# Splitting the first attention head's rotary step between GpSimd (queries) and VectorE (keys), with a new key semaphore and an earlier key doubling

A Trainium2 kernel in raw Bass, reviewed for correctness before it was run.

## The reference

~~~python
import math
import jax, jax.numpy as jnp
from jax import lax
import numpy as np
D_MODEL = 1024
BATCH = 1
SEQ = 1024
DEPTH = 1
M_HEADS = 4
M_QK_DIM = 128
M_V_DIM = 256
M_QK = M_HEADS * M_QK_DIM
M_WIDTH = M_HEADS * M_V_DIM
M_CHUNK = 64
CONV_WIDTH = 4
A_HEADS = 8
A_HEAD_DIM = 64
A_V_DIM = 2 * A_HEAD_DIM
A_QK = A_HEADS * 2 * A_HEAD_DIM
A_WIDTH = A_HEADS * A_V_DIM
Q_BLOCK = 128
ROPE_THETA = 500000.0
ROPE_DIMS = A_HEAD_DIM // 4
EPS = 1e-6
SPLIT_SIZES = (2 * M_QK, M_WIDTH, 4 * M_HEADS, M_WIDTH, M_WIDTH, A_QK, A_QK, A_WIDTH, A_WIDTH, 2 * D_MODEL)
IN_COLS = sum(SPLIT_SIZES)
kernel_name = "hybrid_mlstm_diffattn_gated_block"
def _rmsnorm(x, g):
    xf = x.astype(jnp.float32)
    y = xf * lax.rsqrt(jnp.mean(xf * xf, axis=-1, keepdims=True) + EPS)
    return (y * g.astype(jnp.float32)).astype(x.dtype)
def _rope_partial(x):
    S = x.shape[-2]
    half = ROPE_DIMS // 2
    inv = ROPE_THETA ** (-jnp.arange(0, ROPE_DIMS, 2, dtype=jnp.float32) / ROPE_DIMS)
    ang = jnp.arange(S, dtype=jnp.float32)[:, None] * inv[None, :]
    cos, sin = jnp.cos(ang), jnp.sin(ang)
    xf = x.astype(jnp.float32)
    x1, x2, rest = xf[..., :half], xf[..., half:ROPE_DIMS], xf[..., ROPE_DIMS:]
    out = jnp.concatenate([x1 * cos - x2 * sin, x2 * cos + x1 * sin, rest], axis=-1)
    return out.astype(x.dtype)
def _centred_dwconv(x, w, b):
    C = x.shape[-1]
    left = CONV_WIDTH // 2
    y = lax.conv_general_dilated(x, w[:, None, :].astype(x.dtype), window_strides=(1,),
                                 padding=[(left, CONV_WIDTH - 1 - left)],
                                 dimension_numbers=('NWC', 'WIO', 'NWC'), feature_group_count=C)
    return y + b.astype(x.dtype)
def _mlstm_chunkwise(q, k, v, i_pre, log_f):
    N, H, S, dk = q.shape
    dv = v.shape[-1]
    L = M_CHUNK
    nc = S // L
    f32 = jnp.float32
    q = q.astype(f32) * (dk ** -0.5)
    def chunk(t):
        return jnp.moveaxis(t.astype(f32).reshape(t.shape[:2] + (nc, L) + t.shape[3:]), 2, 0)
    qc, kc, vc, ic = chunk(q), chunk(k), chunk(v), chunk(i_pre)
    ac = jnp.cumsum(chunk(log_f), axis=-1)
    causal = jnp.tril(jnp.ones((L, L), dtype=bool))
    def body(carry, xs):
        C, n, m = carry
        qb, kb, vb, ib, ab = xs
        D = ab[..., :, None] - ab[..., None, :] + ib[..., None, :]
        D = jnp.where(causal, D, -jnp.inf)
        inter = ab + m[..., None]
        mj = jnp.maximum(inter, jnp.max(D, axis=-1))
        w_inter = jnp.exp(inter - mj)
        s = jnp.einsum('nhjd,nhsd->nhjs', qb, kb) * jnp.exp(D - mj[..., None])
        num = w_inter[..., None] * jnp.einsum('nhjd,nhde->nhje', qb, C) + jnp.einsum('nhjs,nhse->nhje', s, vb)
        den = w_inter * jnp.einsum('nhjd,nhd->nhj', qb, n) + jnp.sum(s, axis=-1)
        h = num / jnp.maximum(jnp.abs(den), jnp.exp(-mj))[..., None]
        A = ab[..., -1]
        g = A[..., None] - ab + ib
        m_new = jnp.maximum(A + m, jnp.max(g, axis=-1))
        wk = jnp.exp(g - m_new[..., None])
        decay = jnp.exp(A + m - m_new)
        C_new = decay[..., None, None] * C + jnp.einsum('nhs,nhsd,nhse->nhde', wk, kb, vb)
        n_new = decay[..., None] * n + jnp.einsum('nhs,nhsd->nhd', wk, kb)
        return (C_new, n_new, m_new), h
    init = (jnp.zeros((N, H, dk, dv), f32), jnp.zeros((N, H, dk), f32), jnp.zeros((N, H), f32))
    _, hs = lax.scan(body, init, (qc, kc, vc, ic, ac))
    return jnp.moveaxis(hs, 0, 2).reshape(N, H, S, dv)
def _diff_attention(q, k, v, lam):
    B, H, _, S, dh = q.shape
    nb = S // Q_BLOCK
    scale = dh ** -0.5
    qb = jnp.moveaxis(q.reshape(B, H, 2, nb, Q_BLOCK, dh), 3, 0)
    def block(qblk):
        s = jnp.einsum('bhcqd,bhckd->bhcqk', qblk, k).astype(jnp.float32) * scale
        p = jax.nn.softmax(s, axis=-1)
        a = p[:, :, 0] - lam * p[:, :, 1]
        return jnp.einsum('bhqk,bhke->bhqe', a, v.astype(jnp.float32))
    out = lax.map(block, qb)
    return jnp.moveaxis(out, 0, 2).reshape(B, H, S, 2 * dh).astype(v.dtype)
def _layer(x, layer_idx, pre_g, w_in, conv_w, conv_b, gate_b, m_norm_g, lambda_qk, a_norm_g,
           w_branch_m, w_branch_a, b_merge, w_out, post_g):
    B, S, _ = x.shape
    xn = _rmsnorm(x, pre_g)
    proj = xn @ w_in
    cuts = [int(c) for c in np.cumsum(SPLIT_SIZES)[:-1]]
    m_qk, m_v, m_g, m_o, m_z, a_q, a_k, a_v, a_z, g_merge = jnp.split(proj, cuts, axis=-1)
    m_qk = jax.nn.silu(_centred_dwconv(m_qk, conv_w, conv_b))
    mq, mk = jnp.split(m_qk, 2, axis=-1)
    mq = mq.reshape(B, S, M_HEADS, M_QK_DIM).transpose(0, 2, 1, 3)
    mk = mk.reshape(B, S, M_HEADS, M_QK_DIM).transpose(0, 2, 1, 3)
    mv = m_v.reshape(B, S, M_HEADS, M_V_DIM).transpose(0, 2, 1, 3)
    gates = (m_g.reshape(B, S, 4, M_HEADS) + gate_b).astype(jnp.float32).transpose(2, 0, 3, 1)
    i_fw, f_fw, i_bw, f_bw = gates[0], gates[1], gates[2], gates[3]
    q2 = jnp.concatenate([mq, jnp.flip(mq, 2)], axis=0)
    k2 = jnp.concatenate([mk, jnp.flip(mk, 2)], axis=0)
    v2 = jnp.concatenate([mv, jnp.flip(mv, 2)], axis=0)
    i2 = jnp.concatenate([i_fw, jnp.flip(i_bw, -1)], axis=0)
    lf2 = jax.nn.log_sigmoid(jnp.concatenate([f_fw, jnp.flip(f_bw, -1)], axis=0))
    h2 = _mlstm_chunkwise(q2, k2, v2, i2, lf2)
    h = h2[:B] + jnp.flip(h2[B:], 2)
    h = _rmsnorm(h.transpose(0, 2, 1, 3), m_norm_g.reshape(M_HEADS, M_V_DIM)).astype(x.dtype)
    h_a = jax.nn.sigmoid(m_o) * h.reshape(B, S, M_WIDTH) * jax.nn.silu(m_z)
    aq = _rope_partial(a_q.reshape(B, S, A_HEADS, 2, A_HEAD_DIM).transpose(0, 2, 3, 1, 4))
    ak = _rope_partial(a_k.reshape(B, S, A_HEADS, 2, A_HEAD_DIM).transpose(0, 2, 3, 1, 4))
    av = a_v.reshape(B, S, A_HEADS, A_V_DIM).transpose(0, 2, 1, 3)
    lam_init = 0.8 - 0.6 * math.exp(-0.3 * layer_idx)
    lq = lambda_qk.astype(jnp.float32)
    lam = jnp.exp(jnp.sum(lq[0] * lq[1])) - jnp.exp(jnp.sum(lq[2] * lq[3])) + lam_init
    o = _diff_attention(aq, ak, av, lam)
    o = _rmsnorm(o, a_norm_g).astype(jnp.float32) * (1.0 - lam_init)
    o = o.astype(x.dtype).transpose(0, 2, 1, 3).reshape(B, S, A_WIDTH)
    h_b = o * jax.nn.silu(a_z)
    g = jax.nn.sigmoid(g_merge + b_merge)
    g_a, g_b = jnp.split(g, 2, axis=-1)
    y = g_a * (h_a @ w_branch_m) + g_b * (h_b @ w_branch_a)
    out = y @ w_out
    return x + _rmsnorm(out, post_g)
def setup_inputs(seed: int = 0) -> dict:
    key = jax.random.key(seed)
    ks = jax.random.split(key, 16)
    f32 = jnp.float32
    nrm = lambda k, shp, s: (jax.random.normal(k, shp, f32) * s)
    x = nrm(ks[0], (BATCH, SEQ, D_MODEL), 1.0)
    pre_norm_g = 1.0 + nrm(ks[1], (DEPTH, D_MODEL), 0.02)
    w_in = nrm(ks[2], (DEPTH, D_MODEL, IN_COLS), D_MODEL ** -0.5)
    conv_w = nrm(ks[3], (DEPTH, CONV_WIDTH, 2 * M_QK), CONV_WIDTH ** -0.5)
    conv_b = nrm(ks[4], (DEPTH, 2 * M_QK), 0.02)
    f_base = jnp.linspace(3.0, 6.0, M_HEADS, dtype=f32)
    zero = jnp.zeros((M_HEADS,), f32)
    gate_base = jnp.stack([zero, f_base, zero, f_base])[None]
    gate_b = gate_base + nrm(ks[5], (DEPTH, 4, M_HEADS), 0.1)
    m_norm_g = 1.0 + nrm(ks[6], (DEPTH, M_WIDTH), 0.02)
    lambda_qk = nrm(ks[7], (DEPTH, 4, A_HEAD_DIM), 0.1)
    a_norm_g = 1.0 + nrm(ks[8], (DEPTH, A_V_DIM), 0.02)
    w_branch_m = nrm(ks[9], (DEPTH, M_WIDTH, D_MODEL), M_WIDTH ** -0.5)
    w_branch_a = nrm(ks[10], (DEPTH, A_WIDTH, D_MODEL), A_WIDTH ** -0.5)
    b_merge = nrm(ks[11], (DEPTH, 2 * D_MODEL), 0.02)
    w_out = nrm(ks[12], (DEPTH, D_MODEL, D_MODEL), D_MODEL ** -0.5)
    post_norm_g = 1.0 + nrm(ks[13], (DEPTH, D_MODEL), 0.02)
    return {"x": x, "pre_norm_g": pre_norm_g, "w_in": w_in, "conv_w": conv_w, "conv_b": conv_b,
            "gate_b": gate_b, "m_norm_g": m_norm_g, "lambda_qk": lambda_qk, "a_norm_g": a_norm_g,
            "w_branch_m": w_branch_m, "w_branch_a": w_branch_a, "b_merge": b_merge, "w_out": w_out,
            "post_norm_g": post_norm_g}
def reference(x, pre_norm_g, w_in, conv_w, conv_b, gate_b, m_norm_g, lambda_qk, a_norm_g,
              w_branch_m, w_branch_a, b_merge, w_out, post_norm_g):
    for l in range(DEPTH):
        x = _layer(x, l, pre_norm_g[l], w_in[l], conv_w[l], conv_b[l], gate_b[l], m_norm_g[l],
                   lambda_qk[l], a_norm_g[l], w_branch_m[l], w_branch_a[l], b_merge[l], w_out[l],
                   post_norm_g[l])
    return x
_drawn_inputs = setup_inputs
def setup_inputs(seed=0):
    import zlib
    import numpy as np
    out = dict(_drawn_inputs(seed))
    spreads = {}
    factors = {'conv_b': 7.969, 'm_norm_g': 7.125, 'a_norm_g': 4.69, 'b_merge': 8.0, 'post_norm_g': 3.88}
    for name, (base, spread) in spreads.items():
        noise = np.random.default_rng([zlib.crc32(name.encode()), seed]).standard_normal(out[name].shape)
        drawn = base * np.exp(spread * noise) if base else spread * noise
        out[name] = __import__('jax').numpy.asarray(drawn.astype(out[name].dtype))
    for name, factor in factors.items():
        out[name] = (out[name] * factor).astype(out[name].dtype)
    return out
~~~

## The kernel before

This version passed the check below.

Parts that the change does not touch are left out, as marked.

~~~python
import math
from contextlib import ExitStack
import numpy as np
import concourse.bass as bass
from concourse import mybir
P = 128
D = 1024
S = 1024
KT = D // P
ST = S // P
HALF = 512
MH, MQK, MV = 4, 128, 256
NC = S // P
AH, AD, AV = 8, 64, 128
CONV = 4
THETA, ROPE = 500000.0, AD // 4
EPS = 1e-6
LAM_INIT = 0.8 - 0.6 * math.exp(-0.3 * 0)
MASKED = -1e30
SPLITS = (2 * MH * MQK, MH * MV, 4 * MH, MH * MV, MH * MV, 2 * AH * AD, 2 * AH * AD, AH * AV, AH * AV, 2 * D)
C_MQK, C_MV, C_MG, C_MO, C_MZ, C_AQ, C_AK, C_AV, C_AZ, C_GM, IN_COLS = (
    int(c) for c in np.cumsum((0,) + SPLITS))
G_M = 8
G_A = G_M + 8 * MH
G_GL = G_A + 4 * (AH - 1)
G_G = G_GL + 4
G_FA = G_G + 8
G_FB = G_FA + KT
G_O = G_FB + KT
G_END = G_O + KT
F32 = mybir.dt.float32
F32R = mybir.dt.float32r
ALU = mybir.AluOpType
ACT = mybir.ActivationFunctionType
AX_X = mybir.AxisListType.X
PASSES = ((0, 0), (0, 1), (1, 0))
K_ID, K_REV, K_MASK, K_COS, K_SIN = 0, P, 2 * P, 4 * P, 4 * P + S
K_END = 4 * P + 2 * S
Q_M, Q_B, Q_WINTER, Q_EMJ, Q_WK = range(5)
ROWS = 32 + MH
V_CW, V_CB, V_MG = 0, CONV * 2 * MH, (CONV + 1) * 2 * MH
V_BM, V_AG, V_PG = V_MG + KT, V_MG + 3 * KT, V_MG + 3 * KT + 1
V_ROWS = V_PG + KT
PREP_DVE = ("wg_zero", "wg_hi", "wg_lo", "ident_r", "mask_r", "vecs", "conv0", "again", "bmerge", "post_g", "pick",
# ... lines 45 to 47 left out
PREP_ACT = ("lam_exp", "exp_f", "ln_f", "decay", "w_inter", "emj", "w_k")
N_SMALL = 14
def prep_dve_at(name):
    return PREP_DVE.index(name) + 1
def prep_act_at(name):
    return PREP_ACT.index(name) + 1
def is_zero(h):
    return isinstance(h, int) and h == 0
def round_of(q, i):
    return 1 + i if q == 0 else 2 + 2 * q + i
V_ROUND = (0, 3)
V_AT, K_AT = 5, 7
# ... lines 60 to 64 left out
def hybrid_block(nc, x, pre_norm_g, w_in, conv_w, conv_b, gate_b, m_norm_g, lambda_qk, a_norm_g,
                 w_branch_m, w_branch_a, b_merge, w_out, post_norm_g, consts, out):
    ctx = ExitStack()
    with ctx:
        def sb(name, shape, dt=F32, at=ctx):
            return at.enter_context(nc.sbuf_tensor(name, shape, dt))
        def sem(name):
            return ctx.enter_context(nc.semaphore(name))
        def signal(name, per_head=1, base=0):
            return Signal(sem(name), per_head, base)
        spill_m = nc.dram_tensor("spill_m", [2, KT, P, S], F32, kind="Internal").ap()
        spill_a = nc.dram_tensor("spill_a", [2, KT, P, S], F32, kind="Internal").ap()
        spill_g = nc.dram_tensor("spill_g", [2 * KT, P, S], F32, kind="Internal").ap()
# ... lines 78 to 193 left out
        ys, orow = hT, ya
        outT = [qkf[:, 0], qkf[:, 1]]
        sqT = [fw[:], fb[:]]
        ps = ctx.enter_context(nc.psum_tensor("ps", [P, 8, HALF], F32))
        x_loaded = [sem(f"x_loaded{i}") for i in range(4)]
        first_loaded = sem("first_loaded")
        small_loaded = sem("small_loaded")
        rope_loaded = sem("rope_loaded")
        raw_loaded = [sem(f"raw_loaded{i}") for i in range(2)]
        spilled_m = [sem(f"spilled_m{i}") for i in range(2)]
# ... lines 204 to 236 left out
        num_done = signal("num_done", 8)
        den_chain = signal("den_chain", 24)
        h_done = signal("h_done", 8)
        state_done = signal("state_done", 7)
        chi_done = signal("chi_done", 7)
        clo_done = signal("clo_done", 7)
        gate_dve = signal("gate_dve", 12)
        gate_act = signal("gate_act", 10)
        conv_dve = signal("conv_dve", 14)
        conv_act = signal("conv_act", 6)
        qk_hi = signal("qk_hi", 2)
        qk_lo = signal("qk_lo", 2)
        tr_done = signal("tr_done", 10, 6)
        tr_read = signal("tr_read", 10, 6)
        tr_hi = signal("tr_hi", 4)
        hsp_hi = signal("hsp_hi", 4)
        hsplit_done = signal("hsplit_done", 4)
        hs_act = signal("hs_act", 3)
        hs_done = signal("hs_done", 1)
        shuf_done = sem("shuf_done")
        rope_done = sem("rope_done")
        a_qk_hi = signal("a_qk_hi", 4)
        k_doubled = sem("k_doubled")
        a_qk_lo = signal("a_qk_lo", 4)
        a_score = signal("a_score", 16)
        a_max = signal("a_max", 16)
        a_exp = signal("a_exp", 16)
        a_mix = signal("a_mix", 32)
        a_tr = signal("a_tr", 18)
        a_tr_hi = signal("a_tr_hi", 18)
        a_tr_read = signal("a_tr_read", 18)
        a_pv = signal("a_pv", 4)
        a_of = signal("a_of", 4)
        a_osq = signal("a_osq", 4)
        a_ss = signal("a_ss", 4)
        a_rs = signal("a_rs", 8)
        a_ost = signal("a_ost", 8)
        a_ohi = signal("a_ohi", 4)
        a_olo = signal("a_olo", 4)
        a_gate_dve = signal("a_gate_dve", 3)
        a_gate_act = signal("a_gate_act", 3)
        bias_set = sem("bias_set")
        f_abs = sem("f_abs")
# ... lines 280 to 295 left out
        def _(sp):
            def load_weights(base, per_head, h, j, src, col0):
                assert per_head % 2 == 0
                g, b = tile_no(base, per_head, h, j)
                if not (isinstance(g, int) and g < 2):
                    sp.wait_ge(w_split, 2 * g - 2)
                    if not isinstance(g, int):
                        sp.sem_inc(step_begun, 1)
                sp.dma_start(raw[b][:], src[:, :, bass.ds(col0, P)]).then_inc(raw_loaded[b], 16)
            for t in range(4):
# ... lines 306 to 334 left out
            for e in range(2):
                load_weights(0, 0, 0, 6 + e, w_in_v, C_MV + e * P)
            sp.dma_start(cos[:], consts[:, K_COS:K_COS + S]).then_inc(rope_loaded, 16)
            sp.dma_start(sin[:], consts[:, K_SIN:K_SIN + S]).then_inc(rope_loaded, 16)
            def m_head(h, last):
                for e in range(2):
                    load_weights(G_M, 8, h, 2 * e, w_in_v, C_MO + e * P + h * MV)
                    load_weights(G_M, 8, h, 2 * e + 1, w_in_v, C_MZ + e * P + h * MV)
                if not last:
                    load_weights(G_M, 8, h, 4, w_in_v, C_MQK + MQK + h * MQK)
                    load_weights(G_M, 8, h, 5, w_in_v, C_MQK + (MH + 1) * MQK + h * MQK)
                    load_weights(G_M, 8, h, 6, w_in_v, C_MV + MV + h * MV)
                    load_weights(G_M, 8, h, 7, w_in_v, C_MV + MV + P + h * MV)
                else:
                    for j, c in enumerate((C_AQ, C_AK, C_AV, C_AZ)):
                        load_weights(G_M, 8, h, 4 + j, w_in_v, c)
            with sp.Fori(0, MH - 1) as h:
                m_head(h, False)
            m_head(MH - 1, True)
            def store_a(h, n):
                sp.wait_ge(a_olo.sem, a_olo.after(h, n))
                sp.dma_start(spill_a[:, bass.ds(h, 1), :, 2 * n * P:2 * (n + 1) * P].rearrange(
                    "i one p s -> p i (one s)"), osp[:].bitcast(F32)).then_inc(spilled_a, 16)
            def double_keys(hh):
                own = (slice(0, AD), slice(AD, P))
                for c in range(2):
                    sp.wait_ge(a_qk_lo.sem, a_qk_lo.after(hh, c))
                    sp.dma_start(ks[own[1 - c], c].bitcast(F32), ks[own[c], c].bitcast(F32)).then_inc(k_doubled, 16)
            def a_tiles(h, first):
                for j, c in enumerate((C_AQ, C_AK, C_AV, C_AZ)):
                    load_weights(G_A, 4, h, j, w_in_v, c + P + h * P)
                    if j == 2:
                        double_keys(h)
                    if not first:
                        store_a(h - 1, j)
            a_tiles(0, True)
            with sp.Fori(1, AH - 1) as h:
                a_tiles(h, False)
            for i in range(4):
                load_weights(G_GL, 0, 0, i, w_in_v, C_GM + (4 + i) * P)
                if i == 2:
                    double_keys(AH - 1)
                store_a(AH - 2, i)
            for j in range(2):
                load_weights(G_G, 0, 0, j, w_in_v, C_GM + (8 + j) * P)
                store_a(AH - 1, j)
            for j in range(2, 4):
                store_a(AH - 1, j)
            for i in range(2):
                sp.wait_ge(spilled_m[i], 16 + 16 * 2 * MH)
            sp.wait_ge(spilled_a, 16 + 16 * 4 * AH)
            def load_h(n, k):
                dst, spill = ((hT, spill_m), (xs, spill_a))[n]
# ... lines 388 to 395 left out
            def load_gate(i, par):
                sp.dma_start(qkf[:, par], spill_g[bass.ds(i, 1)].rearrange("one p s -> (one p) s")) \
                    .then_inc(g_loaded[par], 16)
            def branch(n, base, weights, first):
                with sp.Fori(first, KT // 2) as c:
                    for j in range(2):
                        load_weights(base, 2, c, j, weights, 2 * P * c + j * P)
# ... lines 403 to 432 left out
        def _(pool):
            def split_weights(base, per_head, h, j):
                g, b = tile_no(base, per_head, h, j)
                pool.wait_ge(raw_loaded[b], 16 * ((per_head // 2) * h + ((base + j) // 2 + 1)))
                if not (isinstance(g, int) and g < 2):
                    pool.wait_ge(proj_done, 2 * g - 2)
                pool.tensor_tensor(wsp[b][:, 0], raw[b][:], ones[:, 0:1].unsqueeze(2).to_broadcast([P, KT, P]),
                                   ALU.mult).then_inc(w_split, 1)
                pool.wait_ge(w_split, 2 * g + 1)
                pool.tensor_tensor(wsp[b][:, 1], raw[b][:], wsp[b][:, 0].bitcast(F32),
                                   ALU.subtract).then_inc(w_split, 1)
            def rope(hh, n):
                for half in range(2):
                    cols = slice(half * HALF, (half + 1) * HALF)
                    turn = 4 * hh + (n + half)
                    pool.wait_ge(shuf_done, turn + 1)
                    own, other = qkf[:, n // 2, cols], (rawa, rawb)[n // 2][:, cols]
                    pool.tensor_tensor(own, own, cos[:, cols], ALU.mult).then_inc(rope_done, 1)
                    pool.tensor_tensor(other, other, sin[:, cols], ALU.mult).then_inc(rope_done, 1)
                    pool.wait_ge(rope_done, 3 * turn + 2)
                    pool.tensor_tensor(own, own, other, ALU.add).then_inc(rope_done, 1)
            def with_rope(base, per_head, h, j, hh):
                split_weights(base, per_head, h, j)
                split_weights(base, per_head, h, j + 1)
                split_weights(base, per_head, h, j + 2)
                rope(hh, 0)
                split_weights(base, per_head, h, j + 3)
                rope(hh, 2)
            pool.wait_ge(consts_set, 2)
            for j in range(G_M):
                split_weights(0, 0, 0, j)
            pool.wait_ge(rope_loaded, 16 * 2)
            with pool.Fori(0, MH - 1) as h:
                for j in range(8):
                    split_weights(G_M, 8, h, j)
            for j in range(4):
                split_weights(G_M, 8, MH - 1, j)
            with_rope(G_M, 8, MH - 1, 4, 0)
            with pool.Fori(0, AH - 1) as h:
                with_rope(G_A, 4, h, 0, h + 1)
            with pool.Fori(0, (G_END - G_GL) // 2) as c:
                for j in range(2):
                    split_weights(G_GL, 2, c, j)
        @block.tensor
        def _(pe):
            def proj_half(base, per_head, h, j, half, moving=xs, amid=None, amid_at=KT // 2):
                g, b = tile_no(base, per_head, h, j)
                if half == 0:
                    pe.wait_ge(w_split, 2 * g + 2)
                if not is_zero(g):
                    pe.wait_ge(proj_read, 2 * g + half - 1)
                cols = slice(half * HALF, (half + 1) * HALF)
                for k in range(KT):
                    if amid is not None and k == amid_at:
                        amid()
                    for n, (wl, xl) in enumerate(PASSES):
                        mm = pe.matmul(ps[:, half, :], wsp[b][:, wl, k, :], moving[:, xl, k, cols],
                                       start=(k == 0 and n == 0), stop=(k == KT - 1 and n == 2))
                mm.then_inc(proj_done, 1)
# ... lines 492 to 539 left out
            pe.matmul(ps[:, 7, 0:NC * 5 * MH], rev[:], colrev[:].rearrange("p c q m -> p (c q m)"),
                      start=True, stop=True).then_inc(prep_pe, 1)
            def tr_round(h, k, srcs, first=False):
                bank = (7, 2)[k % 2]
                if not first:
                    pe.wait_ge(tr_read.sem, tr_read.after(h, k) - 2)
                for q, src in enumerate(srcs):
                    mm = pe.transpose(ps[:, bank, q * P:(q + 1) * P], src, ident[:])
                mm.then_inc(tr_done.sem, 1)
            def k_rounds(h):
                pe.wait_ge(conv_dve.sem, conv_dve.after(h + 1, 13))
                for i in range(2):
                    tr_round(h, 6 + i, [qkf[:, 1, c * P:(c + 1) * P] for c in range(4 * i, 4 * i + 4)])
            def v_rounds(h, e, first=False):
                g, _ = tile_no(G_M, 8, h, 6 + e)
                pe.wait_ge(proj_read, 2 * g + 2)
                for i in range(2):
                    tr_round(h, 4 + 4 * e + i, [vz[:, e, c * P:(c + 1) * P] for c in range(4 * i, 4 * i + 4)], first)
            def chunk(r, t):
                return t if r == 0 else NC - 1 - t
# ... lines 560 to 625 left out
            def a_scores(h, q):
# ... lines 627 to 629 left out
                for c in range(2):
# ... lines 631 to 638 left out
                    mm.then_inc(a_score.sem, 1)
            def a_round(h, k, srcs, first=False):
                if not first:
                    pe.wait_ge(a_tr_read.sem, a_tr_read.after(h, k) - 1)
# ... lines 643 to 659 left out
            def squares(h, n):
                pe.wait_ge(a_osq.sem, a_osq.after(h, n))
                pe.matmul(ps[:, 7, 2 * P:4 * P], ones[:], osq[:], start=True, stop=True).then_inc(a_ss.sem, 1)
            def a_head(h, first, last):
                def filler(n, amid=None):
                    if not last:
# ... lines 666 to 672 left out
                if first:
                    pe.wait_ge(proj_read, 2 * (G_M + 8 * (MH - 1) + 7) + 2)
                v_round(0)
                filler(0)
# ... lines 677 to 745 left out
        def _(dve):
# ... lines 747 to 825 left out
            def conv_taps(hn, j):
# ... lines 827 to 832 left out
                dve.tensor_scalar(y, src[:, 0:S], hcv[:, j, 0:1], hcv[:, j, CONV:CONV + 1],
                                  ALU.mult, ALU.add).then_inc(conv_dve.sem, 1)
                for w in range(1, CONV):
                    dve.wait_ge(conv_dve.sem, conv_dve.after(hn, n + w - 1))
                    dve.scalar_tensor_tensor(y, src[:, w:w + S], hcv[:, j, w:w + 1], y,
                                             ALU.mult, ALU.add).then_inc(conv_dve.sem, 1)
                dve.wait_ge(conv_dve.sem, conv_dve.after(hn, n + CONV - 1))
                dve.scalar_tensor_tensor(qkf[:, j], y, -1.0, y, ALU.mult, ALU.min).then_inc(conv_dve.sem, 1)
            def conv_logsig(hn, j):
                dve.wait_ge(conv_act.sem, conv_act.after(hn, 2 * j + 1))
# ... lines 843 to 920 left out
            def gate_logsig(h, e, part):
# ... lines 922 to 926 left out
                if part == 1:
                    dve.wait_ge(gate_dve.sem, gate_dve.after(h, n + 1))
                    dve.tensor_tensor(ab[:, 1], ab[:, 0], ab[:, 1], ALU.add).then_inc(gate_dve.sem, 1)
            def gate_final(h, e):
                dve.wait_ge(gate_act.sem, gate_act.after(h, 5 * e + 4))
# ... lines 932 to 943 left out
            def m_step(h, t):
# ... lines 945 to 976 left out
                def add_intra(r):
                    src = ps[:, (4, 7)[r], 0:MV + 2]
                    if t > 0:
                        return dve.tensor_tensor(num[:, r], src, num[:, r], ALU.add)
                    return dve.tensor_copy(num[:, r], src)
                dve.wait_ge(intra_done.sem, intra_done.after(h, t))
                add_intra(0)
                if t < NC - 1:
# ... lines 985 to 990 left out
                    else:
                        dve.wait_ge(clo_done.sem, clo_done.after(h, t - 1))
                        for r in range(2):
                            dve.scalar_tensor_tensor(cf[:, r, 0:MV], cf[:, r, 0:MV], hd[:, 8 * r + t:8 * r + t + 1],
                                                     upd[:, r], ALU.mult, ALU.add)
                            d = dve.scalar_tensor_tensor(cf[:, r, MV:MV + 2], cf[:, r, MV:MV + 2],
                                                         hd[:, 8 * r + t:8 * r + t + 1], nup[:, r], ALU.mult, ALU.add)
                    d.then_inc(state_done.sem, 1)
                add_intra(1).then_inc(num_done.sem, 1)
# ... lines 1000 to 1015 left out
                for r in range(2):
# ... lines 1017 to 1019 left out
                    else:
                        d = dve.scalar_tensor_tensor(hacc[:, c], num[:, r, 0:MV], dsm[:, 2, r:r + 1], hacc[:, c],
                                                     ALU.mult, ALU.add)
                d.then_inc(h_done.sem, 1)
            def h_out(h, e, between=None):
                for k in (2 * e, 2 * e + 1):
                    i = k % 2
                    dve.wait_ge(tr_done.sem, tr_done.after(h, k))
                    if k > 0:
                        dve.wait_ge(hsplit_done.sem, hsplit_done.after(h, k - 1))
                    dve.tensor_tensor(hst[:], ps[:, (7, 2)[k % 2], :], zg[:, e, i * HALF:(i + 1) * HALF],
                                      ALU.mult).then_inc(tr_read.sem, 1)
                    if i == 0 and between is not None:
                        between()
                    dve.wait_ge(hsp_hi.sem, hsp_hi.after(h, k))
                    dve.tensor_tensor(hsp[i][:, 1], hst[:], hsp[i][:, 0].bitcast(F32), ALU.subtract) \
                        .then_inc(hsplit_done.sem, 1)
            def shuffle(hh, n):
                swap = [(i + ROPE // 2) % ROPE if i < ROPE else i for i in range(32)]
                for half in range(2):
                    cols = slice(half * HALF, (half + 1) * HALF)
                    if is_zero(hh):
                        g, _ = tile_no(G_M, 8, MH - 1, 4 + n // 2)
                    else:
                        g, _ = tile_no(G_A, 4, hh - 1, n // 2)
                    dve.wait_ge(proj_read, 2 * g + half + 1)
                    dve.sem_inc(step_begun, 1)
                    dve.stream_shuffle((rawa, rawb)[n // 2][:, cols], qkf[:, n // 2, cols], swap).then_inc(shuf_done, 1)
            own = (slice(0, AD), slice(AD, P))
            def k_low(hh, comps=(0, 1)):
                for c in comps:
                    dve.wait_ge(a_qk_hi.sem, a_qk_hi.after(hh, c))
                    dve.tensor_tensor(ks[own[c], c, 1], qkf[own[c], 1], ks[own[c], c, 0].bitcast(F32),
                                      ALU.subtract).then_inc(a_qk_lo.sem, 1)
            def q_low(hh, c):
                dve.wait_ge(a_qk_hi.sem, a_qk_hi.after(hh, 2 + c))
                dve.tensor_tensor(qs[own[1 - c], c], qkf[own[c], 0], qs[own[c], c].bitcast(F32),
                                  ALU.subtract).then_inc(a_qk_lo.sem, 1)
            def m_head(h, last):
                dve.tensor_copy(hc[:], col[:, :, :, bass.ds(h, 1)].rearrange("p c q one -> p c (q one)")) \
                    .then_inc(hcols.sem, 1)
                dve.tensor_copy(hd[:], decay[:, bass.ds(h, 1), :].rearrange("p one c -> p (one c)")).then_inc(hcols.sem, 1)
                dve.tensor_copy(hg[:], vecs[:, bass.ds(V_MG + 2 * h, 2)]).then_inc(hcols.sem, 1)
                nxt = (h + 1) if not last else 0
                dve.tensor_copy(hcv[:], conv_cols[:, :, :, bass.ds(nxt, 1)].rearrange("p q w one -> p q (w one)")) \
                    .then_inc(hcols.sem, 1)
                diagonals(h, 0)
                for t in range(NC):
                    m_step(h, t)
                gate_abs(h, 1, 1)
                dve.wait_ge(hs_act.sem, hs_act.after(h, 2))
                for c in range(NC):
                    d = dve.tensor_scalar(hacc[:, c], hacc[:, c], hstat[:, 1, c:c + 1], None, ALU.mult)
                d.then_inc(hs_done.sem, 1)
                gate_logsig(h, 1, 1)
                gate_final(h, 1)
                h_out(h, 0)
                if not last:
                    conv_taps(h + 1, 0)
                    conv_taps(h + 1, 1)
                else:
                    shuffle(0, 0)
                h_out(h, 1, between=None if last else lambda: conv_logsig(h + 1, 0))
                if not last:
                    conv_logsig(h + 1, 1)
                    conv_final(h + 1, 0)
                    v_low(h + 1, 0)
                    conv_final(h + 1, 1)
                    qk_low(h + 1, 0)
                    qk_low(h + 1, 1)
                    v_low(h + 1, 1)
                else:
                    shuffle(0, 2)
                    k_low(0)
                    for c in range(2):
                        q_low(0, c)
            with dve.Fori(0, MH - 1) as h:
                m_head(h, False)
            m_head(MH - 1, True)
            def mix(h, q):
                b = q % 2
                dve.wait_ge(a_exp.sem, a_exp.after(h, 2 * q + 1))
                dve.reciprocal(rden[:, 0], den[:, b]).then_inc(a_mix.sem, 1)
                dve.wait_ge(a_mix.sem, a_mix.after(h, 4 * q))
                dve.tensor_scalar(rden[:, 1, 0:1], rden[:, 0, 1:2], neglam[:], None, ALU.mult).then_inc(a_mix.sem, 1)
                if q >= 2:
                    dve.wait_ge(a_tr.sem, a_tr.after(h, round_of(q - 2, 1)))
                dve.tensor_scalar(am[b][:], pr[:, 0], rden[:, 0, 0:1], None, ALU.mult).then_inc(a_mix.sem, 1)
                dve.wait_ge(a_mix.sem, a_mix.after(h, 4 * q + 2))
                dve.scalar_tensor_tensor(am[b][:], pr[:, 1], rden[:, 1, 0:1], am[b][:], ALU.mult,
                                         ALU.add).then_inc(a_mix.sem, 1)
            def maxima(h, q):
                for c in range(2):
                    dve.wait_ge(a_score.sem, a_score.after(h, 2 * q + c))
                    dve.tensor_reduce(nmax[:, q % 2, c:c + 1], ps[:, 2 + 2 * c:4 + 2 * c, :].rearrange("p b k -> p (b k)"),
# ... lines 1115 to 1126 left out
            def o_out_gate(h, n):
# ... lines 1128 to 1134 left out
                dve.tensor_tensor(osp[:, 1], ost[:], osp[:, 0].bitcast(F32), ALU.subtract).then_inc(a_olo.sem, 1)
            def a_head(h, first, last):
                maxima(h, 0)
                if first:
                    dve.wait_ge(proj_read, 2 * G_A)
                dve.scalar_tensor_tensor(aw[:], vz[:, 1], -1.0, vz[:, 1], ALU.mult, ALU.min) \
# ... lines 1141 to 1143 left out
                for q in range(ST):
# ... lines 1145 to 1157 left out
                    if q == 0:
                        if not first:
                            o_out_gate(h - 1, 3)
                        dve.wait_ge(a_gate_act.sem, a_gate_act.after(h, 1))
# ... lines 1162 to 1182 left out
            def merge(n, base):
                with dve.Fori(0, KT // 2) as c:
                    for par in range(2):
                        i = KT * n + 2 * c + par
                        z = qkf[:, par]
                        dve.wait_ge(g_loaded[par], 16 * (KT // 2 * n + c + 1))
                        dve.wait_ge(f_product, i + 1)
# ... lines 1190 to 1198 left out
                        else:
                            dve.tensor_tensor(fw[:], fw[:], fb[:], ALU.mult).then_inc(f_product, 1)
                            dve.wait_ge(f_product, i + 2)
                            dve.tensor_tensor(yd, yd, fw[:], ALU.add).then_inc(f_y, 1)
                            dve.wait_ge(y_hi, 2 * c + par + 1)
                            dve.tensor_tensor(ys[:, 1, bass.ds(2 * c + par, 1), :].rearrange("p one s -> p (one s)"), yd,
                                              ys[:, 0, bass.ds(2 * c + par, 1), :].rearrange(
                                                  "p one s -> p (one s)").bitcast(F32),
                                              ALU.subtract).then_inc(y_lo, 1)
            dve.sem_inc(f_product, 1)
            merge(0, G_FA)
            merge(1, G_FB)
# ... lines 1211 to 1221 left out
            for t in range(ST):
                dve.scalar_tensor_tensor(orow[:, t], orow[:, t], tail_stat[:, t:t + 1], xres[:, t],
                                         ALU.mult, ALU.add).then_inc(o_out, 1)
        @block.scalar
        def _(act):
# ... lines 1227 to 1251 left out
            for t in range(ST):
                act.wait_ge(x_loaded[t % 4], 16 * (t // 4 + 1))
                act.activation(rawb[:], xin[t % 4], ACT.Square, accum_out=xstat[:, 0, t:t + 1]).then_inc(x_stat, 1)
                act.wait_ge(x_stat, 3 * t + 1)
                act.activation(xstat[:, 1, t:t + 1], xstat[:, 0, t:t + 1], ACT.Ln, bias=eps[:], scale=1.0 / D) \
# ... lines 1257 to 1265 left out
            def conv_exp(hn, j):
                act.wait_ge(conv_dve.sem, conv_dve.after(hn, 10 + j))
                act.activation(qkf[:, j], qkf[:, j], ACT.Exp).then_inc(conv_act.sem, 1)
            def qk_high(hn, j):
                act.wait_ge(conv_dve.sem, conv_dve.after(hn, 12 + j))
                act.activation((qT, kT)[j][:, 0], qkf[:, j], ACT.Copy).then_inc(qk_hi.sem, 1)
            def read_conv(base, per_head, h, hn, j, tile):
                for half in range(2):
# ... lines 1274 to 1348 left out
            def read_oz(h, n):
                j, half = divmod(n, 2)
                cols = slice(half * HALF, (half + 1) * HALF)
                if n == 4:
                    act.wait_ge(gate_dve.sem, gate_dve.after(h, 1))
                read_half(G_M, 8, h, j, half, rawb[:, cols] if j % 2 == 0 else zg[:, j // 2, cols])
            def read_qk(h, j, half, last):
                if not last:
                    read_conv_half(G_M, 8, h, j, 4 + j, half)
                else:
                    read_rope(G_M, 8, h, 0, 2 * j, half)
            def m_step(h, t, last):
                act.wait_ge(score_done.sem, score_done.after(h, t))
# ... lines 1362 to 1385 left out
                    gate_exp_ln(h, 0, 1)
                elif t == 6:
                    gate_exp(h, 0)
                elif t == 7:
                    gate_exp_ln(h, 1, 0)
                if t < NC - 1:
                    read_oz(h, t + 1)
                else:
                    read_qk(h, 0, 0, last)
                if t > 0:
                    act.wait_ge(inter_done.sem, inter_done.after(h, t - 1))
                    act.wait_ge(h_done.sem, h_done.after(h, t - 1))
                    for r in range(2):
                        a = act.activation(num[:, r], ps[:, (5, 3)[r], 0:MV + 2], ACT.Copy,
                                           scale=hc[:, 8 * r + t, Q_WINTER:Q_WINTER + 1])
                    a.then_inc(intersc_done.sem, 1)
                if t < NC - 1:
                    act.wait_ge(state_done.sem, state_done.after(h, t))
                    act.activation(cs[:, 0], cf[:], ACT.Copy).then_inc(chi_done.sem, 1)
            own = (slice(0, AD), slice(AD, P))
            def k_high(hh):
                act.wait_ge(rope_done, 3 * (4 * hh + 3) + 3)
                for c in range(2):
                    act.activation(ks[own[c], c, 0], qkf[own[c], 1], ACT.Copy).then_inc(a_qk_hi.sem, 1)
            def q_high(hh, comps=(0, 1)):
                for c in comps:
                    act.activation(qs[own[c], c], qkf[own[c], 0], ACT.Copy).then_inc(a_qk_hi.sem, 1)
            def read_rope(base, per_head, h, hh, n, half):
                if half == 0 and not is_zero(hh):
                    act.wait_ge(a_qk_lo.sem, a_qk_lo.after(hh, 3) - 4)
                read_half(base, per_head, h, (4 if is_zero(hh) else 0) + n // 2, half,
                          qkf[:, n // 2, half * HALF:(half + 1) * HALF], scale=(AD ** -0.5 if n == 0 else 1.0))
            def m_head(h, last):
                def read_v(e, half):
                    read_half(G_M, 8, h, 6 + e, half, vz[:, e, half * HALF:(half + 1) * HALF])
                read_oz(h, 0)
                for t in range(NC):
                    m_step(h, t, last)
                act.wait_ge(h_done.sem, h_done.after(h, NC - 1))
                junk = kseq[:].rearrange("p c d -> p (c d)").bitcast(mybir.dt.bfloat16)
                for c in range(NC):
                    a = act.activation(junk[:, c * MV:(c + 1) * MV], hacc[:, c], ACT.Square,
                                       accum_out=hstat[:, 0, c:c + 1])
# ... lines 1429 to 1446 left out
                        act.dma_start(spill_m[:, bass.ds(2 * h + e, 1), :, i * HALF:(i + 1) * HALF].rearrange(
                            "i one p s -> p i (one s)"), hsp[i].bitcast(F32)).then_inc(spilled_m[i], 16)
                    if e == 0:
                        read_qk(h, 1, 1, last)
                        read_v(0, 0)
                        if not last:
                            conv_exp_ln(h + 1, 0)
                            act.wait_ge(conv_dve.sem, conv_dve.after(h + 1, 5 + CONV - 1))
                            read_v(0, 1)
                if not last:
                    conv_exp(h + 1, 0)
                    conv_exp(h + 1, 1)
                    v_high(h, 0)
                    qk_high(h + 1, 0)
                    read_v(1, 0)
                    k_rows(h)
                    qk_high(h + 1, 1)
                    read_v(1, 1)
                    v_high(h, 1)
                else:
                    read_v(0, 1)
                    read_v(1, 0)
                    k_high(0)
                    q_high(0)
                    read_v(1, 1)
            with act.Fori(0, MH - 1) as h:
                m_head(h, False)
            m_head(MH - 1, True)
            def exps(h, q, comps=(0, 1)):
                b = q % 2
                if q > 0 and 0 in comps:
                    act.wait_ge(a_mix.sem, a_mix.after(h, 4 * q - 1))
                for c in comps:
                    act.wait_ge(a_max.sem, a_max.after(h, 2 * q + c))
                    act.activation(pr[:, c], ps[:, 2 + 2 * c:4 + 2 * c, :].rearrange("p b k -> p (b k)"), ACT.Exp,
                                   bias=nmax[:, b, c:c + 1], accum_out=den[:, b, c:c + 1]).then_inc(a_exp.sem, 1)
            def high_round(h, k, dst):
                act.wait_ge(a_tr.sem, a_tr.after(h, k))
                act.activation(dst, ps[:, 6, :].rearrange("p (k s) -> p k s", k=4), ACT.Copy).then_inc(a_tr_hi.sem, 1)
            def at_dst(q, i):
                return at_s[:, 0, 4 * i:4 * i + 4, (q % 2) * P:(q % 2 + 1) * P]
            def o_read(h, n):
                act.wait_ge(a_pv.sem, a_pv.after(h, n))
                if n > 0:
# ... lines 1491 to 1499 left out
            def o_high(h, n):
                act.wait_ge(a_ost.sem, a_ost.after(h, 2 * n + 1))
                act.wait_ge(spilled_a, 16 * (4 * h + (n + 1)))
                act.activation(osp[:, 0], ost[:], ACT.Copy).then_inc(a_ohi.sem, 1)
            def a_head(h, first, last):
                def read_filler(n):
                    j, half = divmod(n, 2)
                    if last:
                        read_gate(G_GL, 0, 0, j, half, 4 + j, qkf, bmerge[:, 4 + j:5 + j])
                        return
                    if j < 2:
# ... lines 1511 to 1517 left out
                exps(h, 0)
                if not first:
                    act.wait_ge(a_pv.sem, a_pv.after(h - 1, 3))
                high_round(h, 0, va[:, 0, 0:4, :])
                act.wait_ge(a_gate_dve.sem, a_gate_dve.after(h, 0))
                exp_ln(aw[:], a_gate_act.sem, a_gate_act.after(h, 0))
                read_filler(0)
                if not first:
                    o_rstd(h - 1, 3)
                for q in range(ST):
# ... lines 1528 to 1543 left out
                    if not last and q == 6:
                        act.wait_ge(a_score.sem, a_score.after(h, 15))
                        k_high(h + 1)
                    if q + 1 < ST:
                        read_filler(q + 1)
                    if q == 0 and not first:
                        o_high(h - 1, 3)
                    if q == 1:
# ... lines 1552 to 1567 left out
            with act.Fori(0, 4) as c:
                for j in range(2):
                    act.activation(fbias[:, j:j + 1], bmerge[:, bass.ds(8 + j + 2 * c, 1)], ACT.Copy).then_inc(bias_set, 1)
                    act.wait_ge(bias_set, 2 * c + (j + 1))
                    for half in range(2):
                        read_gate(G_G, 2, c, j, half, 8 + j + 2 * c, qkf, fbias[:, j:j + 1])
            def merge(n, base):
                with act.Fori(0, KT // 2) as c:
# ... lines 1576 to 1615 left out
_INS = ["x", "pre_norm_g", "w_in", "conv_w", "conv_b", "gate_b", "m_norm_g", "lambda_qk", "a_norm_g",
# ... lines 1617 to 1634 left out
def kernel(**inputs):
# ... lines 1636 to 1640 left out
    args = [nc.dram_tensor(n, a.shape, mybir.dt.from_np(a.dtype), kind="ExternalInput").ap()
            for n, a in arrays.items()]
    out = nc.dram_tensor("out", (1, S, D), F32, kind="ExternalOutput").ap()
# ... lines 1644 to 1647 left out
~~~

## The change

At the hand-over from the mLSTM heads to the attention heads, GpSimd used to do all four rotary half-tiles of head 0, mixed with weight splits, and that delayed the first scores. The change lets GpSimd finish the last four weight splits and rotate only the queries, while VectorE rotates the whole key tile and signals `rope_k0`. GpSimd then adds the six missing counts to `rope_done`, so the formulas of later heads still hold. ScalarE starts `k_high(0)` on `rope_k0` alone, and SP issues `double_keys(0)` one weight load earlier.

~~~diff
--- before.py
+++ after.py
@@ -254,8 +254,9 @@
         hs_act = signal("hs_act", 3)
         hs_done = signal("hs_done", 1)
         shuf_done = sem("shuf_done")
         rope_done = sem("rope_done")
+        rope_k0 = sem("rope_k0")
         a_qk_hi = signal("a_qk_hi", 4)
         k_doubled = sem("k_doubled")
         a_qk_lo = signal("a_qk_lo", 4)
         a_score = signal("a_score", 16)
@@ -362,9 +363,9 @@
                     sp.dma_start(ks[own[1 - c], c].bitcast(F32), ks[own[c], c].bitcast(F32)).then_inc(k_doubled, 16)
             def a_tiles(h, first):
                 for j, c in enumerate((C_AQ, C_AK, C_AV, C_AZ)):
                     load_weights(G_A, 4, h, j, w_in_v, c + P + h * P)
-                    if j == 2:
+                    if j == (1 if first else 2):
                         double_keys(h)
                     if not first:
                         store_a(h - 1, j)
             a_tiles(0, True)
@@ -466,9 +467,13 @@
                 for j in range(8):
                     split_weights(G_M, 8, h, j)
             for j in range(4):
                 split_weights(G_M, 8, MH - 1, j)
-            with_rope(G_M, 8, MH - 1, 4, 0)
+            for j in range(4, 8):
+                split_weights(G_M, 8, MH - 1, j)
+            rope(0, 0)
+            pool.wait_ge(rope_k0, 3)
+            pool.sem_inc(rope_done, 6)
             with pool.Fori(0, AH - 1) as h:
                 with_rope(G_A, 4, h, 0, h + 1)
             with pool.Fori(0, (G_END - G_GL) // 2) as c:
                 for j in range(2):
@@ -1045,8 +1050,15 @@
                     dve.wait_ge(proj_read, 2 * g + half + 1)
                     dve.sem_inc(step_begun, 1)
                     dve.stream_shuffle((rawa, rawb)[n // 2][:, cols], qkf[:, n // 2, cols], swap).then_inc(shuf_done, 1)
             own = (slice(0, AD), slice(AD, P))
+            def rope_first_k():
+                dve.wait_ge(shuf_done, 4)
+                dve.wait_ge(rope_loaded, 16 * 2)
+                dve.tensor_tensor(qkf[:, 1], qkf[:, 1], cos[:], ALU.mult).then_inc(rope_k0, 1)
+                dve.tensor_tensor(rawb[:], rawb[:], sin[:], ALU.mult).then_inc(rope_k0, 1)
+                dve.wait_ge(rope_k0, 2)
+                dve.tensor_tensor(qkf[:, 1], qkf[:, 1], rawb[:], ALU.add).then_inc(rope_k0, 1)
             def k_low(hh, comps=(0, 1)):
                 for c in comps:
                     dve.wait_ge(a_qk_hi.sem, a_qk_hi.after(hh, c))
                     dve.tensor_tensor(ks[own[c], c, 1], qkf[own[c], 1], ks[own[c], c, 0].bitcast(F32),
@@ -1089,8 +1101,9 @@
                     qk_low(h + 1, 1)
                     v_low(h + 1, 1)
                 else:
                     shuffle(0, 2)
+                    rope_first_k()
                     k_low(0)
                     for c in range(2):
                         q_low(0, c)
             with dve.Fori(0, MH - 1) as h:
@@ -1403,9 +1416,12 @@
                     act.wait_ge(state_done.sem, state_done.after(h, t))
                     act.activation(cs[:, 0], cf[:], ACT.Copy).then_inc(chi_done.sem, 1)
             own = (slice(0, AD), slice(AD, P))
             def k_high(hh):
-                act.wait_ge(rope_done, 3 * (4 * hh + 3) + 3)
+                if is_zero(hh):
+                    act.wait_ge(rope_k0, 3)
+                else:
+                    act.wait_ge(rope_done, 3 * (4 * hh + 3) + 3)
                 for c in range(2):
                     act.activation(ks[own[c], c, 0], qkf[own[c], 1], ACT.Copy).then_inc(a_qk_hi.sem, 1)
             def q_high(hh, comps=(0, 1)):
                 for c in comps:
@@ -1464,10 +1480,11 @@
                     read_v(1, 1)
                     v_high(h, 1)
                 else:
                     read_v(0, 1)
+                    k_high(0)
                     read_v(1, 0)
-                    k_high(0)
+                    act.wait_ge(rope_done, 3 * 1 + 3)
                     q_high(0)
                     read_v(1, 1)
             with act.Fori(0, MH - 1) as h:
                 m_head(h, False)
~~~

## The check

The check is the build for the chip, then a run in the instruction-level simulator with its race detector on. The run must end, and the outputs must be finite and agree with the reference within bounds. The ways it can end:

A. it passes
B. a data race: two accesses to the same memory (SBUF, PSUM or DRAM) that nothing orders, a PSUM bank conflict among them
C. a semaphore race: a wait that different increments can meet, or an increment or clear that is not ordered with a wait and can change what the wait sees
D. deadlock or hang: instructions wait on each other for ever, whether the build finds the cycle, the simulator stops, or the run times out
E. NaN or inf turns up in an output or on the way
F. wrong values: finite, but they differ from the reference by more than the check allows
G. a read of memory that was never written or still holds another tile's data, or an access out of bounds
H. the build refuses the kernel: no space, an operand or instruction that the hardware rules do not allow, or a check of the builder such as low-precision accumulation
I. the chip stops the program with an error

## The review, before the run

**Key path on VectorE.** `qkf[:, 1]` is written by ScalarE's `read_rope`. `shuffle(0, 2)` waits on `proj_read` for both halves of tile 37 on the same engine, so `rope_first_k` starts after those writes.
- `dve.wait_ge(shuf_done, 4)` covers the two shuffles into `rawb` (two increments per `shuffle` call, two calls).
- `rope_loaded` 32 covers `cos` and `sin`.
- The two multiplies raise `rope_k0` to 2, the add waits for 2 and raises it to 3.
- `k_high(0)` waits for 3, and `k_low(0)` waits on `a_qk_hi`. Safe.

**Reuse of `qkf[:, 1]` and `rawb`.** Head 1's `read_rope` waits for all four `a_qk_lo` of head 0, which come after `k_high`, hence after the VectorE add. `shuffle(1, 2)` then waits on `proj_read` of that tile. Safe.

**Deadlock.** Head 3's last tiles are 36 to 39.
- Splitting 39 waits for `proj_done` 76, which is tile 37, and needs no rope.
- SP loads tile 40 at `w_split` 78 and tile 41 at 80, both reached by tile 39's split. It then waits in `double_keys(0)` for `a_qk_lo` 1 and 2.
- Those need VectorE's key rope and ScalarE's `k_high`, and neither needs tile 42.
- `k_high(0)` now precedes `read_v(1, 0)`. VectorE reaches `rope_k0` through `h_out(h, 1)`, which needs only earlier ScalarE work and PE transposes. No cycle found.

**Key doubling.** Each DMA still waits for its own component's low part, and the high part was written before that. The `k_doubled` count is unchanged.

**Shapes, dtypes, numerics.** The same three fp32 operations run over 1024 columns instead of two runs of 512. All operands start at partition 0. No numeric change.

**Later counts on `rope_done`.** Query rope gives 6 and the `sem_inc` gives 6, so 12 in total. Head 1's turn 4 waits for 14, which is 12 plus its two multiplies. `k_high(1)` waits for 24. The totals are right.

**The doubtful place: `rope_done` at 6.** In `rope(0, 0)` the last add waits for `rope_done` 5 and raises it to 6 on completion. The next lines are `pool.wait_ge(rope_k0, 3)` and `pool.sem_inc(rope_done, 6)`.

`rope_k0` comes from VectorE, whose chain (`shuf_done`, `rope_loaded`) contains nothing of GpSimd's query rope. Nothing makes the `sem_inc` wait for the last add. The Trainium skill's "PSUM — Partial Sum Buffer" page says a sequencer-only increment follows only the dispatch of earlier engine work, not its completion.

If VectorE has already brought `rope_k0` to 3, the semaphore can go 5 → 11 while the add still writes `qkf[:, 0, 512:1024]`. ScalarE's new `act.wait_ge(rope_done, 3 * 1 + 3)` asks for 6. Either the add's own +1 or the bulk +6 satisfies it, and only the first proves that the queries are ready. `q_high(0)` could then read unrotated or half-written queries, and `q_low` would follow it.

The old code never asked for less than 12 here, and every count came from a completing add or multiply. Had ScalarE still waited for 12, both sources would have been required.

Timing does not close it. Six GpSimd operations on 512 columns and VectorE's transpose work, shuffles and three 1024-column operations end at comparable times. A `pool.wait_ge(rope_done, 6)` before the `sem_inc` would order it.

**Other residual risk.** `k_high(0)` and the doubling write `ks` earlier, and the allocation lines are not shown. The new start still follows `h_out(h, 1)`, hence the last mLSTM transposes, so an overlap looks unlikely.

The least trusted lines are the unguarded `pool.sem_inc(rope_done, 6)` together with ScalarE's wait for 6. The version would pass if the simulator treats GpSimd's `sem_inc` as following the completion of earlier GpSimd instructions.

A 0.27, B 0.12, C 0.52, D 0.03, E 0.01, F 0.03, G 0.01, H 0.01, I 0.00
Forecast: C.

## The result

The version failed with a semaphore race.

~~~text
SemaphoreRace: Activation (I-8490) waits for semaphore $167 rope_done >= 6, which can be met by Pool (I-872) (incremented it to 1), Pool (I-873) (incremented it to 2), Pool (I-875) (incremented it to 3), Pool (I-877) (incremented it to 4), Pool (I-878) (incremented it to 5), Pool (I-880) (incremented it to 6) and also by Pool (I-872) (incremented it to 1), Pool (I-873) (incremented it to 2), Pool (I-875) (incremented it to 3), Pool (I-877) (incremented it to 4), Pool (I-878) (incremented it to 5), Pool (I-882) (incremented it to 12): on hardware the wait may pass after either.
~~~

## The repair

A later version passed the same check. Against the failing version:

~~~diff
--- before.py
+++ after.py
@@ -465,19 +465,19 @@
             pool.wait_ge(rope_loaded, 16 * 2)
             with pool.Fori(0, MH - 1) as h:
                 for j in range(8):
                     split_weights(G_M, 8, h, j)
             for j in range(4):
                 split_weights(G_M, 8, MH - 1, j)
             for j in range(4, 8):
                 split_weights(G_M, 8, MH - 1, j)
             rope(0, 0)
-            pool.wait_ge(rope_k0, 3)
+            pool.wait_ge(rope_done, 3 * 1 + 3)
             pool.sem_inc(rope_done, 6)
             with pool.Fori(0, AH - 1) as h:
                 with_rope(G_A, 4, h, 0, h + 1)
             with pool.Fori(0, (G_END - G_GL) // 2) as c:
                 for j in range(2):
                     split_weights(G_GL, 2, c, j)
         @block.tensor
         def _(pe):
             def proj_half(base, per_head, h, j, half, moving=xs, amid=None, amid_at=KT // 2):
~~~

## Why

**The fault.** Three lines meet on one semaphore. In `rope(0, 0)`, the last instruction is `pool.tensor_tensor(own, own, other, ALU.add).then_inc(rope_done, 1)`. The new code follows it with `pool.wait_ge(rope_k0, 3)` and `pool.sem_inc(rope_done, 6)`. On ScalarE, the new `act.wait_ge(rope_done, 3 * 1 + 3)` stands before `q_high(0)`.

**The count.** `rope(0, 0)` runs turns 0 and 1. Each turn raises `rope_done` by one for each of its two multiplies and by one for its add.
- Turn 0 gives 1, 2 and 3: I-872, I-873 and I-875 in the message.
- Turn 1 gives 4 and 5 by its multiplies (I-877, I-878), and 6 by its add (I-880).
- I-882 is the bulk increment by 6. The simulated run brought it to 12, so there the add's increment came first.

Nothing forces that order. The wait before the second add covers 5, which proves only that its inputs are ready. The wait on `rope_k0` holds the bulk increment behind VectorE's key rotation. `rope_first_k` itself waits on `shuf_done`, `rope_loaded` and `rope_k0`, and on nothing that GpSimd's query rotation signals. With the key rotation finished, the semaphore may go 5 → 6 → 12 or 5 → 11 → 12.

ScalarE's wait for 6 is therefore met by the five common increments plus either I-880 or I-882. Those are the two lists in the message. ScalarE's own earlier wait on `rope_k0` in `k_high(0)` does not help: it asks for the same event that releases the bulk increment.

**Why the old code did not have this.** It called `with_rope(G_M, 8, MH - 1, 4, 0)`, whose two `rope` calls make 12 counts, each from a multiply or an add. `k_high(0)` waited for 12. The printed lines of the old code hold no `sem_inc` on `rope_done`.

**The repair.** One line changes: `pool.wait_ge(rope_k0, 3)` becomes `pool.wait_ge(rope_done, 3 * 1 + 3)`. GpSimd is the only writer of `rope_done` in the printed lines. The bulk increment can now issue only after all six completing increments have arrived. ScalarE's wait for 6 is then met by the same six, the second add among them. This is a cure, because the wait once more proves that the queries are rotated.

**Dropping the `rope_k0` wait.** `rope_done` at 12 no longer says that the keys of head 0 are rotated. In the printed lines nobody needs it to. `k_high(0)` waits on `rope_k0` itself. Head 1's `rope` waits for `shuf_done` 5, and VectorE's fifth shuffle comes after `rope_first_k` and `k_low(0)` in its program order. The first multiply wait of head 1, for 14, still counts 12 plus two.

**What has nothing to do with the fault.** The earlier `double_keys(0)`, the move of `k_high(0)` ahead of `read_v(1, 0)`, and `rope_first_k` all stay in the version that passed.

**Not settled.** No run keeps the `rope_k0` wait beside the new one, so whether both together pass is not run. Whether the failing version would ever have produced wrong values is not shown either, since the race ended the check.

## On a chip

It can do harm. The page "PSUM — Partial Sum Buffer" of the Trainium skill counts semaphore operations among the instructions a sequencer executes itself, waiting only for dispatch of earlier engine work, so the bulk increment could release `q_high(0)` while the second add still writes `qkf[:, 0, 512:1024]`, and head 0 could get wrong queries without an error. How often the timing would allow this on a chip is not shown.

## The review in hindsight

The review named the fault and the letter. The deciding step was to ask what the wait before the bulk increment really proves: "Nothing makes the `sem_inc` wait for the last add." It then worked out that ScalarE's 6 can be reached by two sources, which is what the message lists.

Its 5 → 11 is the order that the simulated run did not take; the tool prints 12 because there the add came first, and both describe the same freedom. The remark that a wait for 12 would have required both sources also fits the arithmetic. The line it proposed, `pool.wait_ge(rope_done, 6)` before the `sem_inc`, is the wait the repair puts in, although the repair replaces the `rope_k0` wait where the review would have added to it.

The places it called safe, among them the deadlock walk and the earlier key doubling, are unchanged in the version that passed. Its statement that the two sides end at comparable times is not backed by any run shown.

## What to carry to other kernels

When a bulk `sem_inc` stands in for work moved to another engine, list every wait whose threshold lies below the new total, and check that the bulk increment cannot fill the place of a completing instruction. A wait for another engine's semaphore does not by itself order the bulk increment behind the issuing engine's own last instruction; check that the bulk increment comes behind a wait that proves the earlier completing increments of that same semaphore (such as a wait for the count that they make, which nothing else can supply) or, where they are all the issuing engine's own, behind an explicit drain of that engine. Be most careful where the same change also lowers a threshold, as from 12 to 6 here, since the full total would have required both sources.
